# A change to a kernel

A Trainium2 kernel in Tile. Each change is traced through the code before it is run; then its result is given, and at the end why.

## The inputs

From the reference program:

~~~python
D_MODEL = 1024
BATCH = 1
SEQ = 512
DEPTH = 1
HEAD_DIM = 64
POOL_WINDOWS = (2, 4, 8, 16)
POOL_WIDTH = D_MODEL // 4
POOL_GROUP = POOL_WIDTH // len(POOL_WINDOWS)
RWKV_WIDTH = 3 * D_MODEL // 8
RWKV_HEADS = RWKV_WIDTH // HEAD_DIM
DECAY_LORA = 64
ICLR_LORA = 64
GATE_LORA = 128
VRES_LORA = 32
RWKV_GN_EPS = 64e-5
RWKV_COLS = 3 * RWKV_WIDTH + DECAY_LORA + ICLR_LORA + GATE_LORA
MLSTM_WIDTH = D_MODEL - POOL_WIDTH - RWKV_WIDTH
MLSTM_HEADS = MLSTM_WIDTH // HEAD_DIM
MLSTM_CONV = 4
MLSTM_CHUNK = 64
MLSTM_COLS = 4 * MLSTM_WIDTH + 2 * MLSTM_HEADS
D_MIX = POOL_WIDTH + RWKV_WIDTH + MLSTM_WIDTH
D_IN = POOL_WIDTH + RWKV_COLS + MLSTM_COLS
N_EXPERTS = 32
TOP_K = 4
D_FF = D_MODEL
SWIGLU_LIMIT = 7.0
SWIGLU_ALPHA = 1.702
MOE_BLOCK = 256
LN_EPS = 1e-5
DEEPNORM_ALPHA = (2 * DEPTH) ** 0.25
DEEPNORM_BETA = (8 * DEPTH) ** -0.25
kernel_name = 'hybrid_pool_rwkv7_mlstm_moe_deepnorm'
F32 = jnp.float32
~~~

The reference program's inputs, by name, type and shape:

~~~text
x: float32 [1, 512, 1024]
w_in: float32 [1, 1024, 3212]
pool_w: float32 [1, 4, 64, 64]
pool_scale: float32 [1, 256]
rwkv_mu: float32 [1, 1408]
rwkv_w0: float32 [1, 384]
rwkv_w2: float32 [1, 64, 384]
rwkv_a0: float32 [1, 384]
rwkv_a2: float32 [1, 64, 384]
rwkv_g2: float32 [1, 128, 384]
rwkv_kk_scale: float32 [1, 384]
rwkv_ka: float32 [1, 384]
rwkv_rk: float32 [1, 6, 64]
rwkv_lnx_g: float32 [1, 384]
rwkv_lnx_b: float32 [1, 384]
rwkv_v0: float32 [0, 384]
rwkv_v1: float32 [0, 1024, 32]
rwkv_v2: float32 [0, 32, 384]
mlstm_conv_w: float32 [1, 4, 768]
mlstm_conv_b: float32 [1, 768]
mlstm_b_i: float32 [1, 6]
mlstm_b_f: float32 [1, 6]
mlstm_norm_g: float32 [1, 384]
w_out: float32 [1, 1024, 1024]
ln1_g: float32 [1, 1024]
ln1_b: float32 [1, 1024]
router_w: float32 [1, 1024, 32]
router_b: float32 [1, 32]
w_gate_up: float32 [1, 32, 1024, 2048]
b_gate_up: float32 [1, 32, 2048]
w_down: float32 [1, 32, 1024, 1024]
b_down: float32 [1, 32, 1024]
ln2_g: float32 [1, 1024]
ln2_b: float32 [1, 1024]
~~~

## The kernel

This version passes the check below. Parts that the changes do not touch are left out, as marked.

~~~python
import math
from contextlib import ExitStack
import numpy as np
import concourse.bass as bass
import concourse.tile as tile
from concourse import mybir
import concourse._compat as _compat
def _warn_once_fixed(msg, *args, **kwargs):
    kwargs.pop("level", None)
_compat.warn_once_per_call_stack = _warn_once_fixed
_compat.log.warn_once_per_call_stack = _warn_once_fixed
try:
    bass.log.warn_once_per_call_stack = _warn_once_fixed
except Exception:
    pass
F32 = mybir.dt.float32
F32R = mybir.dt.float32r
BF = mybir.dt.bfloat16
I32 = mybir.dt.int32
U32 = mybir.dt.uint32
AF = mybir.ActivationFunctionType
OP = mybir.AluOpType
AX = mybir.AxisListType
PSUM = bass.MemoryType.PSUM
DRAM = bass.MemoryType.DRAM
T, D, NT, NK = 512, 1024, 4, 8
NE, FF = 32, 1024
KAPPA = math.exp(-0.5)
ALPHA = 2.0 ** 0.25
CAP = 96
OB = 104
PADROWS = 128
CONST_W = {}
def _consts():
    P = np.arange(128)
    cols = {}
    cols["ident"] = np.eye(128)
    strict = (P[:, None] < P[None, :]).astype(np.float64)
    incl = (P[:, None] <= P[None, :]).astype(np.float64)
    cols["mask2"] = np.concatenate([strict, incl], 1)
    cols["mneg"] = np.where(incl > 0, 0.0, -1e30)
    cols["bd1"] = (P[:, None] // 64 == P[None, :] // 64).astype(np.float64)
    sel = np.zeros((128, 3, 128))
    for j in range(3):
        for q in range(128):
            sel[2 * j + q // 64, j, q] = 1.0
    cols["sel"] = sel.reshape(128, 384)
    rc = np.zeros((128, 2, 16))
    rp = np.zeros((128, 2))
    for j in range(2):
        for h in range(2):
            w = (2, 4, 8, 16)[2 * j + h]
            rc[64 * h:64 * h + 64, j, :] = 1.0 / np.minimum(np.arange(16) + 1, w)
            rp[64 * h:64 * h + 64, j] = 1.0 / w
    cols["rc"] = rc.reshape(128, 32)
    cols["rp"] = rp
    cols["iota32"] = np.tile(np.arange(32)[None], (128, 1))
    cols["iota96"] = np.tile(np.arange(CAP)[None], (128, 1))
    cols["tok"] = P[:, None] + 128 * np.arange(4)[None] - T
    cols["pad"] = T + P[:, None]
    cols["cq"] = np.stack([P // 64, P // 32], 1)
    cols["bsel0"] = P[:, None] % 64 - P[None, :] // 64
    cols["bsel2"] = P[:, None] - P[None, :] // 32
    cols["bd2"] = (P[:, None] // 64 == np.arange(2)[None]).astype(np.float64)
    at, parts = {}, []
    n = 0
    for k, a in cols.items():
        at[k] = (n, a.shape[1])
        n += a.shape[1]
        parts.append(a)
    return np.concatenate(parts, 1).astype(np.float32), at
CONSTS, CAT = _consts()
PROWS = [("mu", 11), ("w0", 3), ("a0", 3), ("kks", 3), ("ka", 3), ("rk", 3),
# ... lines 74 to 78 left out
NPR = _n
SLOTS = {k: (2064 if k in "tuws" else 2048, n) for k, n in dict(x=2, y=1, z=1, r=4, l=1, m=4, b=1, t=1, u=1, w=1, s=1, c=1, q=1, k=1).items()}
WC = 536
EARLY, LATE = (0, 1, 5, 6, 7), (2, 3, 4)
RING = "rrrxxbrummmwstmyzqkc"
class Trunk:
    def __init__(self, ctx, tc, a):
        self.ctx, self.tc, self.nc, self.a = ctx, tc, tc.nc, a
    def setup(self):
        nc, tc, a = self.nc, self.tc, self.a
        self.cp = cp = self.ctx.enter_context(tc.tile_pool(name="const", bufs=1))
        self.dp = self.ctx.enter_context(tc.tile_pool(name="dram", bufs=1, space=DRAM))
        self.ident = cp.tile([128, 128], F32, name="ident")
        nc.sync.dma_start(self.ident, a["consts"][:, 0:128])
        self.C = cp.tile([128, CONSTS.shape[1] - 128], F32, name="cst")
        self.c = {k: self.C[:, o - 128:o - 128 + n] for k, (o, n) in CAT.items() if k != "ident"}
        e = cp.tile([128, 2], F32, name="eps")
        self.eps = {v: e[:, q:q + 1] for q, v in enumerate((1e-5, 64e-5))}
        for v, col in self.eps.items():
            nc.vector.memset(col, v)
        self.wd = self.dp.tile([6, T], F32, name="wd")
        self.tab = self.dp.tile([NE * 512, 2], F32, name="tab")
        self.hd = self.dp.tile([T + PADROWS, D], F32, name="hd")
        self.yd = self.dp.tile([T + PADROWS, D], F32, name="yd")
    def params(self):
        nc, a, cp = self.nc, self.a, self.sp
        prow = cp.tile([NPR, 128], F32, name="prow")
# ... lines 106 to 114 left out
        self.pc = cp.tile([128, NPR], F32, name="pcol")
        nc.vector.tensor_copy(self.pc, p[:, :NPR])
        self.omm = cp.tile([128, 11], F32, name="omm")
        nc.vector.tensor_scalar(self.omm, self.col("mu", 0, 11), -1.0, 1.0, OP.mult, OP.add)
        self.half = cp.tile([128, 9], F32, name="half")
        for i, key in enumerate(("w0", "a0", "ka")):
            nc.vector.tensor_scalar(self.half[:, 3 * i:3 * i + 3], self.col(key, 0, 3), 0.5, None, OP.mult)
    def slot(self, tag, name, dt=F32):
        n, bufs = SLOTS[tag]
        return self.gp.tile([128, n], dt, name=name, tag=tag, bufs=bufs)
    def col(self, key, j, n=1):
        return self.pc[:, PAT[key] + j:PAT[key] + j + n]
    def bank(self, tag="ps"):
        return self.ps.tile([128, 512], F32, name=tag, tag=tag, bufs=4 if tag == "ps" else 2)
    def split(self, src, hi, lo, eng=None):
        nc = self.nc
        self.hi_ins = nc.scalar.activation(hi, src, AF.Copy)
        return (eng or nc.vector).tensor_tensor(lo, src, hi, OP.subtract)
    def wtiles(self, k, n):
        return [self.wp.tile([128, WC], dt, name=nm, tag=nm, bufs=self.wbufs[nm])[:, :k * n].rearrange("p (k c) -> p k c", k=k)
                for nm, dt in (("wraw", F32), ("whi", F32R), ("wlo", F32R))]
    def bcast(self, t, src, n):
        return self.nc.scalar.dma_start(t, bass.AP(tensor=src.tensor, offset=src.offset, ap=[[0, 128], [1, n]]))
# ... lines 138 to 157 left out
    def load_w(self, c0, n, m, eng=None):
        src = self.a["w_in"].rearrange("(k p) c -> p k c", p=128)
        out = []
        for q in range(0, NK, m):
            raw, hi, lo = self.wtiles(m, n)
            self.nc.sync.dma_start(raw, src[:, q:q + m, c0:c0 + n])
            self.split(raw, hi, lo, eng)
            out += [(hi[:, k], lo[:, k]) for k in range(m)]
        return out
    def inproj_T(self, c0, eng=None):
        nc = self.nc
        w = self.load_w(c0, 128, 4, eng) if c0 != 1408 else self.w0
        p = self.bank("pi")
        for k in range(NK):
            xh, xl = self.xhi[k // 4][:, k % 4], self.xlo[k // 4][:, k % 4]
            hi, lo = w[k]
            nc.tensor.matmul(p, hi, xh, start=(k == 0), stop=False)
            nc.tensor.matmul(p, hi, xl, start=False, stop=False)
            nc.tensor.matmul(p, lo, xh, start=False, stop=(k == NK - 1))
        return p
    def ml_vo(self):
# ... lines 179 to 212 left out
        for i in range(NT):
            V = self.V1[:, i, :, 0:64]
            mean = self.sp.tile([128, 6], F32, name="vmean", bufs=2)
# ... lines 216 to 238 left out
    def ml_gates(self, gt):
        nc = self.nc
        bias = self.sp.tile([6, 2], F32, name="gbias")
        ps = []
        for q, b in enumerate(("mlstm_b_i", "mlstm_b_f")):
            b = self.a[b]
            nc.sync.dma_start(bias[:, q:q + 1], bass.AP(tensor=b.tensor, offset=b.offset, ap=[[1, 6], [1, 1]]))
            p = self.bank()
            for i in range(NT):
                nc.tensor.transpose(p[0:6, 128 * i:128 * i + 128], gt[:, i, 6 * q:6 * q + 6], self.ident)
            ps.append(p)
        ig, fg = (z[0:6, 1536:2048] for z in self.sqk)
        g, m, QT = self.wdad[0:6], self.cv[0:6, 1024:1536], self.cv[:, 1536:2048]
        ab = u = QT[0:6]
        w = fg
        v4 = lambda x: x.rearrange("p (i t) -> p i t", i=4)
        nc.gpsimd.memset(QT, 0.0)
        nc.gpsimd.memset(m, 1.0)
        nc.gpsimd.memset(v4(m)[:, :, 0:1], 0.0)
        nc.scalar.activation(ig, ps[0][0:6], AF.Identity, bias=bias[:, 0:1])
        nc.scalar.activation(fg, ps[1][0:6], AF.Identity, bias=bias[:, 1:2])
# ... lines 260 to 266 left out
        nc.vector.tensor_tensor(w, g, m, OP.subtract)
        nc.sync.dma_start(self.wd, w)
        nc.vector.tensor_tensor(v4(QT[32:38]), v4(u), v4(w)[:, :, 127:128].to_broadcast([6, 4, 128]), OP.add)
        nc.vector.tensor_copy(QT[64:70, 0:128], w[:, 0:128])
        nc.vector.tensor_tensor(v4(QT[64:70])[:, 1:4], v4(w)[:, 1:4], v4(m)[:, 0:3, 127:128].to_broadcast([6, 3, 128]), OP.add)
        nc.vector.tensor_scalar(QT[96:102], m, -1.0, None, OP.mult)
        nc.scalar.activation(QT[32:38], QT[32:38], AF.Exp)
        nc.scalar.activation(QT[64:70], QT[64:70], AF.Exp)
        nc.scalar.activation(QT[96:102], QT[96:102], AF.Exp)
        self.gate_rows = QT
        wl = self.wl = g[:, 0:4]
        nc.vector.tensor_copy(wl, v4(QT[64:70])[:, :, 127])
    def ml_decays(self):
        nc, QT = self.nc, self.gate_rows
        p = self.bank("pm")
        for j in range(3):
            nc.tensor.matmul(p[:, 4 * j:4 * j + 4], self.c["sel"][0:6, j * 128:j * 128 + 128], self.wl, start=True, stop=True)
        self.cdec = self.sp.tile([128, 3, 4], F32, name="cdec")
        nc.vector.tensor_copy(self.cdec, p[:, :12].rearrange("p (j i) -> p j i", j=3))
        p = self.bank("pm")
        for i in range(NT):
            nc.tensor.transpose(p[:, i * 128:i * 128 + 128], QT[:, i * 128:i * 128 + 128], self.ident)
        self.Q = self.sp.tile([128, 4, 4, 6], F32, name="Q")
        nc.vector.tensor_copy(self.Q, p.rearrange("p (i q r) -> p i q r", i=4, q=4)[:, :, :, 0:6])
    def ml_ready(self):
        self.ml_decays()
        nc = self.nc
        self.mlc = [self.slot(n, "mlc") for n in "cz"]
        self.Cb = [z[:, 1536:1926].rearrange("p (j v) -> p j v", j=3) for z in self.sqk]
        self.CF = self.sV1[:, 1560:1950].rearrange("p (j v) -> p j v", j=3)
        for z in self.sqk:
            nc.gpsimd.memset(z[:, 1536:1926], 0.0)
    def ml_scores(self, i):
# ... lines 300 to 303 left out
        DW = s[0][:, 0:768].rearrange("p (h t) -> p h t", h=6)
        ke = s[1].rearrange("p (h v) -> p h v", h=6)
        nc.sync.dma_start(DW, bass.AP(tensor=self.wd.tensor, offset=self.wd.offset + i * 128, ap=[[0, 128], [T, 6], [1, 128]]))
        nc.vector.tensor_tensor(DW, DW, c["mneg"].unsqueeze(1).to_broadcast([128, 6, 128]), OP.add)
        for h in range(6):
            self.exp_ins = nc.scalar.activation(DW[:, h], DW[:, h], AF.Exp, bias=self.Q[:, i, 0, h:h + 1])
# ... lines 310 to 316 left out
        if i < NT - 1:
            pk = self.bank("pi")
            for j in range(3):
                nc.tensor.transpose(pk[:, j * 128:j * 128 + 128], self.k2[j][:, t], self.ident)
            nc.vector.tensor_tensor(ke, pk[:, :384].rearrange("p (h c) -> p h c", h=6),
                                    self.Q[:, i, 1].unsqueeze(2).to_broadcast([128, 6, 64]), OP.mult)
        return s
    def ml_state(self, i, s, st):
        nc = self.nc
        t = slice(i * 128, i * 128 + 128)
        DW = s[0][:, 0:768].rearrange("p (h t) -> p h t", h=6)
# ... lines 328 to 359 left out
    def ml_out(self, i, s):
# ... lines 361 to 365 left out
        mrs = self.sp.tile([128, 4, 6], F32, name="mrs", bufs=2)
# ... lines 367 to 371 left out
        nc.vector.reduce_sum(v, y, axis=AX.X)
# ... lines 373 to 379 left out
    def rsqrt(self, y, v, eps, t):
        nc = self.nc
        i = nc.scalar.activation(y, v, AF.Sqrt, bias=self.eps[eps])
        if self.exp_ins is not None:
            self.after(i, self.exp_ins)
        nc.vector.reciprocal(y, y)
        nc.vector.scalar_tensor_tensor(t, v, eps, y, OP.add, OP.mult)
        nc.vector.scalar_tensor_tensor(t, t, -0.5, y, OP.mult, OP.mult)
        nc.vector.scalar_tensor_tensor(y, t, 1.5, y, OP.add, OP.mult)
    def head_norm(self, src, dst, eps):
        nc, sm = self.nc, self.sp
        st = sm.tile([128, 6, 6], F32, name="bst", bufs=2)
        mv = sm.tile([128, 6, 2], F32, name="bmv", bufs=2)
        rs = sm.tile([128, 4, 6], F32, name="brs", bufs=2)
        for h in range(6):
            nc.vector.bn_stats(st[:, h], src[:, h])
            nc.vector.bn_aggr(mv[:, h], st[:, h])
        self.rsqrt(rs[:, 1], mv[:, :, 1], eps, rs[:, 2])
        nc.vector.scalar_tensor_tensor(rs[:, 3], mv[:, :, 0], -1.0, rs[:, 1], OP.mult, OP.mult)
        for h in range(6):
            nc.scalar.activation(dst[:, h], src[:, h], AF.Identity, bias=rs[:, 3, h:h + 1], scale=rs[:, 1, h:h + 1])
# ... lines 401 to 432 left out
    def shift_mix(self, p, j, dst):
        nc = self.nc
        nc.scalar.activation(dst, p, AF.Copy, scale=self.omm[:, j:j + 1])
        nc.vector.scalar_tensor_tensor(dst[:, 1:], p[:, :T - 1], self.col("mu", j), dst[:, 1:], OP.mult, OP.add)
    def rwkv_lora(self):
# ... lines 438 to 443 left out
        self.wdad, self.gd = s[:, 768:1280], s[:, 1280:1792]
        self.one = self.sp.tile([128, 4, 129], BF, name="one")
# ... lines 446 to 460 left out
        self.bon = self.sp.tile([128, NT, 3, 2], F32, name="bon")
        self.bonT = self.sp.tile([128, 512], F32, name="bonT")
        nc.gpsimd.memset(self.bonT, 0.0)
        self.Fs = self.sp.tile([128, 3, NT], F32, name="Fs")
        self.M, self.Yrk = [], []
        sm = [self.slot("m", f"M{i}") for i in range(NT)]
# ... lines 467 to 476 left out
    def rwkv_prep(self, j):
        nc, c = self.nc, self.c
        h = self.half
        def proj(n):
            return self.inproj_T(256 + {"r": 0, "k": 384, "v": 768}[n] + 128 * j, nc.gpsimd if j else None)
# ... lines 482 to 484 left out
        kt, at, bt, u = s1[:, 0:512], s1[:, 1548:2060], nr, kk
        v4 = lambda x: x.rearrange("p (i t) -> p i t", i=4)
# ... lines 487 to 493 left out
        mid = self.sp.tile([128, 4, 1], F32, name="mid", bufs=2)
# ... lines 495 to 528 left out
        def flip(src, dst, eng):
            p = self.bank()
            for i in range(NT):
                nc.tensor.transpose(p[:, i * 128:(i + 1) * 128], src[:, i * 128:(i + 1) * 128], self.ident)
            (nc.scalar.activation(dst, p.rearrange("p (i c) -> p i c", i=NT), AF.Copy) if eng else
             nc.vector.tensor_copy(dst, p.rearrange("p (i c) -> p i c", i=NT)))
# ... lines 535 to 550 left out
    def rwkv_scores(self, j, first=False):
        nc, c = self.nc, self.c
        at, bt, kt, cj = self.pj[j]
# ... lines 554 to 567 left out
        for i in range(NT):
            ti = slice(i * 128, i * 128 + 128)
            tm = self.sp.tile([128, 2, 2, 128], F32, name="mkv", tag="mkv", bufs=2)
# ... lines 571 to 592 left out
    def rwkv_base(self):
# ... lines 594 to 599 left out
        md, xd = (self.dp.tile([128, 24, 32], F32, name=n) for n in ("md", "xd"))
# ... lines 601 to 625 left out
    def after(self, ins, what, how=mybir.DependencyClass.NoSync):
        self.tc.add_manual_dep(ins.ins, what.ins.name, mybir.DependencyInfo(how, mybir.DependencyReason.DATA),
                               reason="storage")
# ... lines 629 to 631 left out
        self.XT, self.X = [], []
# ... lines 633 to 661 left out
    def rwkv_inv(self, i):
        nc = self.nc
        put = nc.vector.tensor_copy
        X, XT, M, R = self.X[i], self.XT[i], self.M[i][0], self.R[i]
        xtc, xc = (z[:, 6 * i:6 * i + 6] for z in self.base_out)
        W = R.rearrange("p h c -> p (h c)").rearrange("p (k h c) -> p k h c", k=2, h=6)
        m = M.rearrange("p h t -> p (h t)")
        AT = m[:, 0:384].rearrange("p (j t) -> p j t", j=3)
        U = m[:, 384:768].rearrange("p (h v) -> p h v", h=6)
        YB = self.yb[:, 384 * i:384 * i + 384].rearrange("p (h v) -> p h v", h=6)
        q6 = lambda z, n=192: z[:, :n].rearrange("p (h s) -> p h s", h=6)
        YA = q6(self.yb[:, 1536 + 192 * i:]) if i < 2 else q6(self.ys[:, 192 * (i - 2):])
# ... lines 674 to 717 left out
    def rwkv_chain(self, i, st, w):
        nc = self.nc
        W, AT, U = w
        yrk = self.Yrk[i]
        if i == 0:
            U = W[:, 1]
# ... lines 724 to 743 left out
        py = self.bank()
# ... lines 745 to 752 left out
    def rwkv_bonus(self):
        nc = self.nc
        for i in range(NT):
            b = self.Vt[:, i]
            bon = self.bon[:, i].rearrange("p j h -> p (j h)")
            d = nc.gpsimd.tensor_tensor(b.rearrange("p (h v) -> p h v", h=6), b.rearrange("p (h v) -> p h v", h=6),
                                    bon.unsqueeze(2).to_broadcast([128, 6, 64]), OP.mult)
            for x in self.x_ins.values():
                self.after(d, x)
            nc.gpsimd.tensor_tensor(b, b, self.lnxb, OP.add)
    def rwkv_post(self, i):
        nc = self.nc
        yf = self.Yrk[i]
        y = yf.rearrange("p (h v) -> p h v", h=6)
        self.head_norm(y, y, 64e-5)
        p = self.bank()
        nc.tensor.matmul(p[:, :384], self.gd[:, i * 128:(i + 1) * 128], self.g2t, start=True, stop=True)
        nc.vector.tensor_tensor(yf, yf, self.lnxg, OP.mult)
        nc.vector.tensor_tensor(yf, yf, self.Vt[:, i], OP.add)
        nc.vector.tensor_tensor(yf, yf, p[:, :384], OP.mult)
        return yf
    def prod3(self, o, x, w, first, last):
        nc = self.nc
        nc.tensor.matmul(o, x[0], w[0], start=first, stop=False)
        nc.tensor.matmul(o, x[0], w[1], start=False, stop=False)
        nc.tensor.matmul(o, x[1], w[0], start=False, stop=last)
    def out_weights(self):
        nc = self.nc
        w = [self.slot(n, f"wo{q}", F32R) for q, n in enumerate("xxbmmm")]
        self.mr = [self.slot(n, "mr", F32R)[:, :2048] for n in "ws"]
        at = [(z[:, 1024 * q:1024 * q + 512], z[:, 1024 * q + 512:1024 * q + 1024]) for z in w for q in range(2)]
        self.wo = [[None] * NK for _ in range(2)]
        for n, (z, k) in enumerate([(z, k) for ks in (EARLY, LATE) for z in range(2) for k in ks]):
            raw, hi, lo = (v[:, 0] for v in self.wtiles(1, 512)) if n < 4 else (self.wraw(), *at[n - 4])
            self.ring_ins = nc.sync.dma_start(raw, self.a["w_out"][k * 128:k * 128 + 128, 512 * z:512 * z + 512])
            self.split(raw, hi, lo, nc.gpsimd)
            self.after(self.hi_ins, self.xt_ins)
            self.wo[z][k] = (hi, lo)
    def wraw(self):
        return self.wp.tile([128, WC], F32, name="wraw", tag="wraw", bufs=self.wbufs["wraw"])[:, :512]
    def residual(self):
        nc = self.nc
        self.res = []
        for q in range(2):
            s = self.slot("yq"[q], f"res{q}")
            for j in range(2):
                r = s[:, j * 1024:j * 1024 + 1024]
                d = nc.sync.dma_start(r, self.a["x"][(2 * q + j) * 128:(2 * q + j + 1) * 128])
                self.after(d, self.inv_ins)
                self.res.append(r)
    def out_proj(self, i, y, ks):
        nc = self.nc
        t = slice(i * 128, i * 128 + 128)
        o, n = (0, 5) if ks is EARLY else (1280, 3)
        hi, lo = (self.mr[i % 2][:, o + 128 * n * q:o + 128 * n * (q + 1)].rearrange("p (k t) -> p k t", k=n) for q in range(2))
        if ks is EARLY:
            for k, src in ((0, self.Yp[0][i]), (1, self.Yp[1][i])):
                nc.scalar.activation(hi[:, k], src, AF.Copy)
                nc.gpsimd.tensor_tensor(lo[:, k], src, hi[:, k], OP.subtract)
        p = self.bank("pi")
        for k in range(3):
            nc.tensor.transpose(p[:, k * 128:k * 128 + 128], y[:, k * 128:k * 128 + 128], self.ident)
        self.split(p[:, :384].rearrange("p (k t) -> p k t", k=3), hi[:, n - 3:], lo[:, n - 3:])
        r = self.res[i]
        for z in range(2):
            c = slice(512 * z, 512 * z + 512)
            p = self.bank()
            for q, k in enumerate(ks):
                self.prod3(p, [hi[:, q], lo[:, q]], self.wo[z][k], q == 0, q == n - 1)
            if ks is EARLY:
                nc.vector.scalar_tensor_tensor(r[:, c], r[:, c], ALPHA, p, OP.mult, OP.add)
            else:
                nc.vector.tensor_tensor(r[:, c], r[:, c], p, OP.add)
        if ks is LATE:
            self.layer_norm(self.sp, r, self.lng, self.lnb)
            nc.scalar.dma_start(self.hd[t], r)
    def norm_params(self):
        nc, sp = self.nc, self.sp
        z = sp.tile([128, 2, 2, 128], F32, name="mkv", tag="mkv", bufs=2).rearrange("p a b c -> p (a b c)")
        self.lg = z[:, 0:128].rearrange("p (i e) -> p i e", i=NT)
        self.mk = z[:, 128:256].rearrange("p (i e) -> p i e", i=NT)
        self.v8 = z[:, 256:288].rearrange("p (i e) -> p i e", i=NT)
        self.sm = z[:, 288:292]
        self.val = z[:, 292:308].rearrange("p (i k) -> p i k", i=NT)
        self.G = sp.tile([128, 2, 2, 128], F32, name="mkv", tag="mkv", bufs=2).rearrange("p a b c -> p (a b) c")[:, :, 0:96]
        self.i8 = sp.tile([128, NT, 8], U32, name="i8")
        s = self.slot("t", "ln1")
        self.lng, self.lnb = s[:, 0:1024], s[:, 1024:2048]
        for t, n in ((self.lng, "ln1_g"), (self.lnb, "ln1_b")):
            src = self.a[n]
            d = nc.scalar.dma_start(t, bass.AP(tensor=src.tensor, offset=src.offset, ap=[[0, 128], [1, D]]))
            self.after(d, self.ml_ins)
        s = self.slot("z", "slots")
        self.S = s[:, 0:1536].rearrange("p (i k s) -> p i k s", i=4, k=4)
        self.lt = [s[:, 1536 + 128 * q:1664 + 128 * q] for q in range(2)]
        self.rw = s[:, 1792:2048].rearrange("p (k e) -> p k e", k=NK)
        nc.sync.dma_start(self.rw, self.a["router_w"].rearrange("(k p) e -> p k e", p=128))
        self.rb = self.sp.tile([128, NE], F32, name="rb")
        self.bcast(self.rb, self.a["router_b"], NE)
    def bias_loads(self):
        nc, b, g = self.nc, self.a["b_down"], self.a["b_gate_up"]
        src = lambda q, w: bass.AP(tensor=g.tensor, offset=g.offset + 1024 * q, ap=[[2048, NE], [w, 1024 // w], [1, w]])
        self.braw = [self.wraw()[0:96] for _ in range(2)]
        for q in range(2):
            nc.sync.dma_start(self.braw[q], bass.AP(tensor=b.tensor, offset=b.offset + 512 * q, ap=[[0, 3], [D, NE], [1, 512]]))
        s = self.slot("u", "braw")
        self.graw = [s[:, 512 * q:512 * q + 512] for q in range(3)]
        for q in range(2):
            for h in range(2):
                nc.sync.dma_start(self.graw[q][64 * h:64 * h + 64], src(q, 512))
        for q in range(2):
            nc.sync.dma_start(self.graw[2][:, 256 * q:256 * q + 256], src(q, 256))
    def biases(self):
        nc = self.nc
        self.bdn = self.slot("k", "bdn", F32R)
        for q, raw in enumerate(self.braw):
            hi = self.bdn[0:96, 512 * q:512 * q + 512]
            nc.scalar.activation(hi, raw, AF.Copy)
            nc.gpsimd.tensor_tensor(hi[64:96], raw[64:96], hi[64:96], OP.subtract)
        s = self.slot("l", "mb", F32R)
        z = [s[:, 512 * q:512 * q + 512] for q in range(4)]
        self.b0, self.b2 = z[0:2], z[2:4]
        for n, raw in enumerate(self.graw):
            nc.scalar.activation(z[n], raw, AF.Copy)
            if n < 2:
                nc.gpsimd.tensor_tensor(z[n][64:128], raw[64:128], z[n][64:128], OP.subtract)
            else:
                nc.gpsimd.tensor_tensor(z[3], raw, z[2], OP.subtract)
    def layer_norm(self, sm, r, g, b):
        nc = self.nc
        st = sm.tile([128, 2, 6], F32, name="lst", bufs=2)
        mv = sm.tile([128, 8], F32, name="lmv", bufs=2)
        for q in range(2):
            nc.vector.bn_stats(st[:, q], r[:, 512 * q:512 * q + 512])
        nc.vector.bn_aggr(mv[:, 0:2], st)
        self.rsqrt(mv[:, 3:4], mv[:, 1:2], 1e-5, mv[:, 4:5])
        nc.vector.scalar_tensor_tensor(mv[:, 5:6], mv[:, 0:1], -1.0, mv[:, 3:4], OP.mult, OP.mult)
        for q in range(2):
            c = slice(512 * q, 512 * q + 512)
            nc.scalar.activation(r[:, c], r[:, c], AF.Identity, bias=mv[:, 5:6], scale=mv[:, 3:4])
            nc.vector.tensor_tensor(r[:, c], r[:, c], g[:, c], OP.mult)
            nc.gpsimd.tensor_tensor(r[:, c], r[:, c], b[:, c], OP.add)
    def route_logits(self, i):
        nc, sp, c = self.nc, self.sp, self.c
        r = self.res[i]
        if i == 0:
            self.hT = self.slot("m", "hT")
        hT = self.hT[:, 1024 * (i % 2):1024 * (i % 2) + 1024].rearrange("p (k t) -> p k t", k=NK)
        for q in range(2):
            p = self.bank()
            for k in range(4):
                nc.tensor.transpose(p[:, k * 128:k * 128 + 128], r[:, (4 * q + k) * 128:(4 * q + k) * 128 + 128], self.ident)
            nc.scalar.activation(hT[:, 4 * q:4 * q + 4], p.rearrange("p (k t) -> p k t", k=4), AF.Copy)
        p = self.bank("pm")
        for k in range(NK):
            o = 32 * (k % 4)
            nc.tensor.matmul(p[o:o + 32, 0:128], self.rw[:, k], hT[:, k], start=(k < 4), stop=(k >= 4))
        lt = self.lt[i % 2]
        nc.vector.tensor_copy(lt, p[:, 0:128])
        nc.tensor.transpose(p[:, 128:256], lt, self.ident)
        nc.vector.reduce_sum(self.lg[:, i], p[:, 128:256].rearrange("p (c e) -> p e c", c=4), axis=AX.X)
    def route_slots(self, i0, i1):
        nc, sp, c = self.nc, self.sp, self.c
        if i0 == 0:
            z = self.slot("c", "ohv")
            self.oh = z[:, 0:512].rearrange("p (i k e) -> p i k e", i=4, k=4)
            self.V = z[:, 512:1536].rearrange("p (i k c) -> p i k c", i=4, k=4)
        n, t = i1 - i0, slice(i0, i1)
        i4 = lambda x: x.rearrange("p i k e -> p (i k) e")
        oh, V, S = i4(self.oh[:, t]), i4(self.V[:, t]), i4(self.S[:, t])
        lg, v8, i8, sm = self.lg[:, t], self.v8[:, t], self.i8[:, t], self.sm[:, t]
        nc.vector.tensor_tensor(lg, lg, self.rb.unsqueeze(1).to_broadcast([128, n, NE]), OP.add)
        for i in range(i0, i1):
            nc.vector.max(self.v8[:, i], self.lg[:, i])
            nc.vector.max_index(self.i8[:, i], self.v8[:, i], self.lg[:, i])
        idx, gate, dest = (self.ro[:, q, t] for q in range(3))
        flat = lambda x: x.rearrange("p i k -> p (i k)")
        wide = lambda x, m: flat(x).unsqueeze(2).to_broadcast([128, 4 * n, m])
        nc.vector.tensor_copy(idx, i8[:, :, 0:4])
        nc.vector.tensor_tensor(oh, c["iota32"].unsqueeze(1).to_broadcast([128, 4 * n, NE]), wide(idx, NE), OP.is_equal)
        nc.vector.reduce_sum(self.mk[:, t], self.oh[:, t].rearrange("p i k e -> p i e k"), axis=AX.X)
        nc.vector.tensor_copy(self.mkb[:, t], self.mk[:, t])
        p = self.bank("pi")
        for i in range(i0, i1):
            o = p[:, NE * i:NE * i + NE]
            for ii in range(i):
                nc.tensor.matmul(o, self.onesb, self.mkb[:, ii], start=(ii == 0), stop=False)
            nc.tensor.matmul(o, self.trib, self.mkb[:, i], start=(i == 0), stop=True)
        nc.vector.tensor_tensor(gate, v8[:, :, 0:4], v8[:, :, 0:1].to_broadcast([128, n, 4]), OP.subtract)
        nc.scalar.activation(gate, gate, AF.Exp)
        V0, V1 = V[:, :, 0:32], V[:, :, 32:64]
        pb = p[:, NE * i0:NE * i1].rearrange("p (i e) -> p i e", i=n).unsqueeze(2).to_broadcast([128, n, 4, NE])
        nc.vector.tensor_tensor(self.V[:, t, :, 0:32], self.oh[:, t], pb, OP.mult)
        nc.vector.reduce_sum(flat(dest), V0, axis=AX.X)
        nc.vector.tensor_tensor(S, c["iota96"].unsqueeze(1).to_broadcast([128, 4 * n, CAP]), wide(dest, CAP), OP.is_equal)
        nc.vector.reduce_sum(sm, gate, axis=AX.X)
        nc.vector.reciprocal(sm, sm)
        nc.vector.tensor_tensor(gate, gate, sm.unsqueeze(2).to_broadcast([128, n, 4]), OP.mult)
        nc.gpsimd.tensor_tensor(V1, oh, wide(gate, NE), OP.mult)
        val = self.val[:, t]
        nc.vector.tensor_tensor(val, c["tok"][:, t].unsqueeze(2).to_broadcast([128, n, 4]), dest, OP.subtract)
        nc.vector.tensor_tensor(V0, oh, wide(val, NE), OP.mult)
        p = self.bank()
        for k in range(4 * n):
            nc.tensor.matmul(p[0:CAP, 0:64], S[:, k], V[:, k], start=(k == 0), stop=(k == 4 * n - 1))
        nc.vector.tensor_tensor(self.tt, p[0:CAP, 0:64], self.tt, OP.add)
    def out_init(self, i):
        nc = self.nc
        r = self.res[i]
        G = self.G[:, i]
# ... lines 963 to 966 left out
        GT = self.sp.tile([96, 128], F32R, name="GT", bufs=2)
# ... lines 968 to 975 left out
    def routing_setup(self):
        nc, sp, c = self.nc, self.sp, self.c
        self.onesb = sp.tile([128, 128], BF, name="onesb")
        nc.gpsimd.memset(self.onesb, 1.0)
        self.trib = sp.tile([128, 128], BF, name="trib")
        nc.vector.tensor_copy(self.trib, c["mask2"][:, 0:128])
        self.mkb = sp.tile([128, NT, NE], BF, name="mkb")
        self.ro = self.cp.tile([128, 3, NT, 4], F32, name="ro")
        self.tt = sp.tile([CAP, 64], F32, name="tt")
# ... lines 985 to 990 left out
    def tables(self):
        nc, cp, c = self.nc, self.cp, self.c
        self.gidx = cp.tile([CAP, NE], I32, name="gidx")
        self.sidx = cp.tile([128, 2, NE], I32, name="sidx")
        self.gate = cp.tile([128, 2, NE], F32, name="gate")
        nc.vector.tensor_copy(self.gidx, self.tt[:, 0:32])
        p = self.bank()
        for g, n in enumerate((64, 32)):
            for o in range(0, 128, n):
                nc.tensor.matmul(p[o:o + n, 64 * g:64 * g + 64], self.ident[0:CAP, 64 * g:64 * g + n], self.tt, start=True, stop=True)
        for g in range(2):
            o = 64 * g
            nc.vector.tensor_scalar(self.sidx[:, g], p[:, o:o + 32], 2.0 + 2 * g, c["cq"][:, g:g + 1], OP.mult, OP.add)
            nc.vector.tensor_copy(self.gate[:, g], p[:, o + 32:o + 64])
        p = self.bank()
        for i in range(NT):
            nc.tensor.matmul(p[:, :NE], self.onesb, self.mkb[:, i], start=(i == 0), stop=(i == NT - 1))
        self.cnti = cp.tile([128, NE], I32, name="cnti")
        nc.vector.tensor_copy(self.cnti, p[:, :NE])
        self.mxi = cp.tile([128, 1], I32, name="mxi")
        mx = self.sp.tile([128, 1], F32, name="mx")
        nc.vector.reduce_max(mx, p[:, :NE], axis=AX.X)
        nc.vector.tensor_copy(self.mxi, mx)
    def moe_pools(self, ctx):
        tc = self.tc
        self.nchunk = 0
        self.mw = ctx.enter_context(tc.tile_pool(name="moe", bufs=1, reuse_waits="tile"))
        self.mps = ctx.enter_context(tc.tile_pool(name="mps", bufs=1, space=PSUM))
    def chunk(self):
        tag = RING[self.nchunk % len(RING)]
        self.nchunk += 1
        return self.slot(tag, "wc")[:, 0:2048], self.ring_ins if self.nchunk <= len(RING) else None
    def load(self, dst, src, gate):
        i = self.nc.sync.dma_start(dst, src)
        if gate is not None:
            self.after(i, gate)
    def load_gu(self, e):
        out = []
        for k in range(NK):
            w, gate = self.chunk()
            self.load(w, self.a["w_gate_up"][e, k * 128:(k + 1) * 128], gate)
            out.append(w)
        return out
    def load_dn(self, e):
        out = []
        for k in range(0, NK, 2):
            w, gate = self.chunk()
            self.load(w.rearrange("p (k c) -> p k c", k=2), self.a["w_down"][e, k * 128:(k + 2) * 128].rearrange("(k p) c -> p k c", p=128), gate)
            out += [w[:, 0:1024], w[:, 1024:2048]]
        return out
    def expert_gather(self, e):
        x = self.mw.tile([128, D], F32, name="xg", bufs=2)
        self.nc.gpsimd.indirect_dma_start(out=x[0:CAP], out_offset=None, in_=self.hd,
                                          in_offset=bass.IndirectOffsetOnAxis(ap=self.gidx[:, e:e + 1], axis=0))
        return x
    def tbank(self):
        return self.mps.tile([128, 512], F32, name="tr", tag="tr", bufs=3)
    def expert_xT(self, e, x):
        nc = self.nc
        xT = self.mw.tile([128, NK, CAP], F32, name="xT", bufs=2)
        for q in range(2):
            p = self.tbank()
            for k in range(4):
                nc.tensor.transpose(p[:, k * CAP:k * CAP + CAP], x[0:CAP, (4 * q + k) * 128:(4 * q + k) * 128 + 128], self.ident[0:CAP, 0:CAP])
            nc.scalar.activation(xT[:, 4 * q:4 * q + 4], p[:, :4 * CAP].rearrange("p (k t) -> p k t", k=4), AF.Copy)
        sel = self.mw.tile([128, 2, 128], F32R, name="sel", bufs=2)
        nc.vector.tensor_scalar(sel[:, 0], self.c["bsel0"], 2.0 * e, None, OP.is_equal)
        nc.vector.tensor_scalar(sel[:, 1], self.c["bsel2"], 4.0 * e, None, OP.is_equal)
        return xT, sel
    def gu(self, xT, sel):
        p = [self.mps.tile([128, 512], F32, name=f"gu{q}") for q in range(3)]
        mm = self.nc.tensor.matmul
        for q in range(2):
            mm(p[q], sel[:, 0], self.b0[q], start=True, stop=False)
            mm(p[2], sel[:, 1], self.b2[q], start=(q == 0), stop=False)
        return p
    def gu_mm(self, p, k, xT, w):
        mm = self.nc.tensor.matmul
        w4 = w.rearrange("p (s c f) -> p c s f", s=2, c=4)
        def low():
            for q in range(2):
                for h in range(2):
                    mm(p[q][64 * h:64 * h + 64], xT[:, k, 0:64], w[:, 1024 * q + 512 * h:1024 * q + 512 * h + 512], start=False, stop=(k == NK - 1))
        def high():
            for c in range(4):
                mm(p[2][32 * c:32 * c + 32], xT[:, k, 64:96], w4[:, c], start=False, stop=(k == NK - 1))
        for f in ((high, low) if k % 2 else (low, high)):
            f()
    def swiglu(self, p):
        nc = self.nc
        t = self.mw.tile([128, 2304], F32, name="glu")
        sg, ln, out = t[:, 0:768], t[:, 768:1536], t[:, 1536:2304]
        for o, n, g, l in ((0, 512, p[0], p[1]), (512, 256, p[2][:, 0:256], p[2][:, 256:512])):
            c = slice(o, o + n)
            nc.vector.tensor_scalar(out[:, c], g, 7.0, None, OP.min)
            nc.scalar.activation(sg[:, c], out[:, c], AF.Sigmoid, scale=1.702)
            nc.vector.tensor_scalar(ln[:, c], l, 7.0, -7.0, OP.min, OP.max)
            nc.vector.scalar_tensor_tensor(out[:, c], ln[:, c], 1.0, out[:, c], OP.add, OP.mult)
            nc.vector.tensor_tensor(out[:, c], out[:, c], sg[:, c], OP.mult)
        return out
    def swiglu_T(self, t):
        nc = self.nc
        aT = self.mw.tile([128, 6, 128], F32, name="aT")
        for z0, n in ((0, 4), (4, 2)):
            p = self.tbank()
            for z in range(n):
                nc.tensor.transpose(p[:, z * 128:z * 128 + 128], t[:, (z0 + z) * 128:(z0 + z) * 128 + 128], self.ident)
            nc.scalar.activation(aT[:, z0:z0 + n], p[:, 0:128 * n].rearrange("p (z t) -> p z t", z=n), AF.Copy)
        return aT
    def dn(self, e, aT, wd):
        nc, mm = self.nc, self.nc.tensor.matmul
        p0 = self.mps.tile([128, 512], F32, name="dn0")
        p2 = self.mps.tile([128, 512], F32, name="dn2")[:, 0:256]
        for k in range(NK):
            def low():
                for h in range(2):
                    mm(p0[64 * h:64 * h + 64], aT[:, k % 4, 64 * (k // 4):64 * (k // 4) + 64], wd[k][:, 512 * h:512 * h + 512], start=(k == 0), stop=(k == NK - 1))
            def high():
                for c in range(4):
                    mm(p2[32 * c:32 * c + 32], aT[:, 4 + k % 2, 32 * (k // 2):32 * (k // 2) + 32], wd[k][:, 256 * c:256 * c + 256], start=(k == 0), stop=(k == NK - 1))
# ... lines 1111 to 1113 left out
        for g, p in enumerate((p0, p2)):
            n = 512 >> g
            o = self.mw.tile([128, n], F32, name=f"eo{g}")
# ... lines 1117 to 1147 left out
    def overflow(self):
        nc, tc = self.nc, self.tc
        most = nc.values_load(self.mxi[0:1, 0:1], min_val=0, max_val=T)
        with tc.If(most > CAP):
            with ExitStack() as ctx:
                pool = ctx.enter_context(tc.tile_pool(name="ov", bufs=1))
                wp = ctx.enter_context(tc.tile_pool(name="ovw", bufs=4))
                ps = ctx.enter_context(tc.tile_pool(name="ovp", bufs=1, space=PSUM))
                one = pool.tile([1, OB], F32, name="one1")
# ... lines 1157 to 1163 left out
    def overflow_table(self, pool):
        nc, c = self.nc, self.c
        v = pool.tile([NE, 512, 2], F32, name="otab")
# ... lines 1167 to 1169 left out
        pay = pool.tile([128, NT, 4, 2], F32, name="opay")
        at = pool.tile([128, NT, 4], I32, name="oat")
# ... lines 1172 to 1178 left out
    def overflow_block(self, pool, wp, ps, one, e, s0):
        nc, a = self.nc, self.a
        de = bass.ds(e, 1)
        tb = pool.tile([OB, 2], F32, name="otb")
        nc.sync.dma_start(tb, self.tab.rearrange("(e s) c -> e s c", e=NE)[de, s0:s0 + OB].rearrange("o s c -> (o s) c"))
        ti = pool.tile([OB, 1], I32, name="oti")
        nc.vector.tensor_copy(ti, tb[:, 0:1])
        x = pool.tile([OB, D], F32, name="ox")
        nc.gpsimd.indirect_dma_start(out=x, out_offset=None, in_=self.hd, in_offset=bass.IndirectOffsetOnAxis(ap=ti[:, 0:1], axis=0))
        bb = pool.tile([1, 2 * D], F32, name="obb")
        nc.sync.dma_start(bb, a["b_gate_up"][de])
        def flip(src, name):
            dst = pool.tile([128, NK, OB], F32, name=name)
            for q in range(2):
                p = ps.tile([128, 512], F32, name="otr", tag="otr", bufs=2)
                for k in range(4):
                    nc.tensor.transpose(p[:, k * OB:k * OB + OB], src[:, (4 * q + k) * 128:(4 * q + k) * 128 + 128], self.ident[0:OB, 0:OB])
                nc.vector.tensor_copy(dst[:, 4 * q:4 * q + 4], p[:, :4 * OB].rearrange("p (k t) -> p k t", k=4))
            return dst
        def product(xT, w, n, b):
            p = [ps.tile([OB, 512], F32, name=f"op{q}") for q in range(n // 512)]
            for k in range(NK):
                wt = wp.tile([128, 2 * D], F32, name="ow")[:, :n]
                nc.sync.dma_start(wt, w[de, k * 128:(k + 1) * 128].rearrange("o p c -> (o p) c"))
                for q in range(n // 512):
                    nc.tensor.matmul(p[q], xT[:, k], wt[:, 512 * q:512 * q + 512], start=(k == 0), stop=(b is None and k == NK - 1))
            if b is not None:
                for q in range(n // 512):
                    nc.tensor.matmul(p[q], one, b[:, 512 * q:512 * q + 512], start=False, stop=True)
            return p
        p = product(flip(x, "oxT"), a["w_gate_up"], 2 * D, bb)
        act = pool.tile([OB, D], F32, name="oact")
        sg = pool.tile([OB, 512], F32, name="osg")
        ln = pool.tile([OB, 512], F32, name="oln")
# ... lines 1213 to 1220 left out
        o = pool.tile([OB, D], F32, name="oo")
        for q in range(2):
            nc.vector.tensor_scalar(o[:, 512 * q:512 * q + 512], p[q], tb[:, 1:2], None, OP.mult)
        nc.gpsimd.indirect_dma_start(out=self.yd, out_offset=bass.IndirectOffsetOnAxis(ap=ti[:, 0:1], axis=0),
                                     in_=o, in_offset=None, compute_op=OP.add)
    def tail(self, out):
        nc, tc, a = self.nc, self.tc, self.a
        self.exp_ins = None
        with tc.tile_pool(name="tail", bufs=1, reuse_waits="tile") as tp:
            g = tp.tile([128, D], F32, name="g2")
            b = tp.tile([128, D], F32, name="b2")
            self.bcast(g, a["ln2_g"], D)
            self.bcast(b, a["ln2_b"], D)
            for i in range(NT):
                t = slice(i * 128, i * 128 + 128)
                r = tp.tile([128, D], F32, name="yt", bufs=4)
                nc.sync.dma_start(r, self.yd[t])
                self.layer_norm(tp, r, g, b)
                (nc.scalar if i % 2 else nc.sync).dma_start(out[t], r)
def trunk(tc, a, out):
    nc = tc.nc
    with ExitStack() as ctx:
# ... lines 1243 to 1245 left out
        with ExitStack() as c0:
            t.gp = c0.enter_context(tc.tile_pool(name="gp", bufs=1))
            with ExitStack() as c1:
                t.wp = c1.enter_context(tc.tile_pool(name="wp", bufs=1))
                t.sp = c1.enter_context(tc.tile_pool(name="small", bufs=1))
                t.ps = c1.enter_context(tc.tile_pool(name="psum", bufs=1, space=PSUM))
# ... lines 1252 to 1292 left out
                for i in range(NT):
                    t.out_proj(i, ym[i], EARLY)
                yr = [t.rwkv_post(i) for i in range(NT)]
                t.norm_params()
                t.biases()
                for i in range(NT):
                    t.out_proj(i, yr[i], LATE)
                for i in range(NT):
                    t.route_logits(i)
                t.route_slots(0, 3)
                t.route_slots(3, 4)
                t.tables()
# ... lines 1305 to 1311 left out
NAMES = ['x', 'w_in', 'pool_w', 'pool_scale', 'rwkv_mu', 'rwkv_w0', 'rwkv_w2', 'rwkv_a0', 'rwkv_a2', 'rwkv_g2',
         'rwkv_kk_scale', 'rwkv_ka', 'rwkv_rk', 'rwkv_lnx_g', 'rwkv_lnx_b', 'mlstm_conv_w', 'mlstm_conv_b',
         'mlstm_b_i', 'mlstm_b_f', 'mlstm_norm_g', 'w_out', 'ln1_g', 'ln1_b', 'router_w', 'router_b',
         'w_gate_up', 'b_gate_up', 'w_down', 'b_down', 'ln2_g', 'ln2_b']
def kernel(**inputs):
    import concourse.bacc as bacc
    from concourse.bass_utils import run_bass_kernel_spmd
    nc = bacc.Bacc("TRN2", target_bir_lowering=False, num_devices=1)
    arrays = {n: np.ascontiguousarray(np.asarray(inputs[n])[0]) for n in NAMES}
    arrays["consts"] = CONSTS
    args = {n: nc.dram_tensor(n, a.shape, mybir.dt.from_np(a.dtype), kind="ExternalInput").ap() for n, a in arrays.items()}
    out = nc.dram_tensor("out", (T, D), F32, kind="ExternalOutput").ap()
    with tile.TileContext(nc) as tc:
        trunk(tc, args, out)
    r = run_bass_kernel_spmd(nc, [arrays], core_ids=[0])
    return r.results[0]["out"].reshape(1, T, D)
~~~

## The check

Each version is built for the chip and then run in the instruction-level simulator with its race detector on. The run must end, and the outputs must be finite and agree with the reference within bounds. A version can fail by a data race, a semaphore race, a deadlock, NaN or inf, wrong values, a read of memory that it has not written, or a refusal by the build. The simulator fills memory that was never written with NaN and refuses most reads of bytes that still belong to an earlier tile. Tile gives a tile its slot at its first write; tiles of one tag take their slots in the order in which the code first writes them, while other ready work may be reordered; a deadlock over slots is found when the kernel is built.

## Change 1, to the kernel above

~~~diff
--- before.py
+++ after.py
@@ -40,11 +40,11 @@
     cols["mask2"] = np.concatenate([strict, incl], 1)
     cols["mneg"] = np.where(incl > 0, 0.0, -1e30)
     cols["bd1"] = (P[:, None] // 64 == P[None, :] // 64).astype(np.float64)
-    sel = np.zeros((128, 3, 128))
+    sel = np.zeros((128, 128))
     for j in range(3):
         for q in range(128):
-            sel[2 * j + q // 64, j, q] = 1.0
-    cols["sel"] = sel.reshape(128, 384)
+            sel[32 * j + 2 * j + q // 64, q] = 1.0
+    cols["sel"] = sel
     rc = np.zeros((128, 2, 16))
     rp = np.zeros((128, 2))
     for j in range(2):
@@ -274,13 +274,14 @@
         nc.scalar.activation(QT[64:70], QT[64:70], AF.Exp)
         nc.scalar.activation(QT[96:102], QT[96:102], AF.Exp)
         self.gate_rows = QT
-        wl = self.wl = g[:, 0:4]
-        nc.vector.tensor_copy(wl, v4(QT[64:70])[:, :, 127])
+        self.wl = self.wdad[0:96, 0:12]
+        nc.vector.memset(self.wl, 0.0)
+        for j in range(3):
+            nc.vector.tensor_copy(self.wl[32 * j:32 * j + 6, 4 * j:4 * j + 4], v4(QT[64:70])[:, :, 127])
     def ml_decays(self):
         nc, QT = self.nc, self.gate_rows
         p = self.bank("pm")
-        for j in range(3):
-            nc.tensor.matmul(p[:, 4 * j:4 * j + 4], self.c["sel"][0:6, j * 128:j * 128 + 128], self.wl, start=True, stop=True)
+        nc.tensor.matmul(p[:, 0:12], self.c["sel"][0:96], self.wl, start=True, stop=True)
         self.cdec = self.sp.tile([128, 3, 4], F32, name="cdec")
         nc.vector.tensor_copy(self.cdec, p[:, :12].rearrange("p (j i) -> p j i", j=3))
         p = self.bank("pm")
@@ -824,8 +825,10 @@
             else:
                 nc.vector.tensor_tensor(r[:, c], r[:, c], p, OP.add)
         if ks is LATE:
-            self.layer_norm(self.sp, r, self.lng, self.lnb)
-            nc.scalar.dma_start(self.hd[t], r)
+            self.mv[i] = self.ln_stats(self.sp, r)
+    def norm_rows(self, i):
+        self.ln_apply(self.res[i], self.mv[i], self.lng, self.lnb)
+        self.nc.scalar.dma_start(self.hd[i * 128:i * 128 + 128], self.res[i])
     def norm_params(self):
         nc, sp = self.nc, self.sp
         z = sp.tile([128, 2, 2, 128], F32, name="mkv", tag="mkv", bufs=2).rearrange("p a b c -> p (a b c)")
@@ -849,6 +852,24 @@
         nc.sync.dma_start(self.rw, self.a["router_w"].rearrange("(k p) e -> p k e", p=128))
         self.rb = self.sp.tile([128, NE], F32, name="rb")
         self.bcast(self.rb, self.a["router_b"], NE)
+        self.mv = [None] * NT
+        gb, col, rwb, sums, ones = self.lt[0][0:16], self.lt[1][:, 0:16], s[:, 0:256], s[:, 256:320], s[:, 512:640]
+        for q, n in enumerate(("ln1_g", "ln1_b")):
+            nc.sync.dma_start(gb[8 * q:8 * q + 8], self.a[n].rearrange("(k p) -> k p", p=128))
+        nc.gpsimd.memset(ones, 1.0)
+        p = self.bank("pm")
+        nc.tensor.transpose(p[:, 0:16], gb, self.ident[0:16, 0:16])
+        nc.vector.tensor_copy(col, p[:, 0:16])
+        wide = lambda x: x.unsqueeze(2).to_broadcast([128, NK, NE])
+        rwb = rwb.rearrange("p (k e) -> p k e", k=NK)
+        nc.gpsimd.tensor_tensor(rwb, self.rw, wide(col[:, 8:16]), OP.mult)
+        nc.gpsimd.tensor_tensor(self.rw, self.rw, wide(col[:, 0:8]), OP.mult)
+        nc.vector.reduce_sum(sums[:, 0:32], rwb.rearrange("p k e -> p e k"), axis=AX.X)
+        nc.vector.reduce_sum(sums[:, 32:64], self.rw.rearrange("p k e -> p e k"), axis=AX.X)
+        p = self.bank("pm")
+        nc.tensor.matmul(p[:, 0:64], ones, sums, start=True, stop=True)
+        nc.vector.tensor_tensor(self.rb, p[:, 0:32], self.rb, OP.add)
+        nc.vector.scalar_tensor_tensor(self.rw, p[:, 32:64].unsqueeze(1).to_broadcast([128, NK, NE]), -1.0 / D, self.rw, OP.mult, OP.add)
     def bias_loads(self):
         nc, b, g = self.nc, self.a["b_down"], self.a["b_gate_up"]
         src = lambda q, w: bass.AP(tensor=g.tensor, offset=g.offset + 1024 * q, ap=[[2048, NE], [w, 1024 // w], [1, w]])
@@ -878,15 +899,18 @@
                 nc.gpsimd.tensor_tensor(z[n][64:128], raw[64:128], z[n][64:128], OP.subtract)
             else:
                 nc.gpsimd.tensor_tensor(z[3], raw, z[2], OP.subtract)
-    def layer_norm(self, sm, r, g, b):
+    def ln_stats(self, sm, r):
         nc = self.nc
         st = sm.tile([128, 2, 6], F32, name="lst", bufs=2)
-        mv = sm.tile([128, 8], F32, name="lmv", bufs=2)
+        mv = sm.tile([128, 8], F32, name="lmv", bufs=4)
         for q in range(2):
             nc.vector.bn_stats(st[:, q], r[:, 512 * q:512 * q + 512])
         nc.vector.bn_aggr(mv[:, 0:2], st)
         self.rsqrt(mv[:, 3:4], mv[:, 1:2], 1e-5, mv[:, 4:5])
         nc.vector.scalar_tensor_tensor(mv[:, 5:6], mv[:, 0:1], -1.0, mv[:, 3:4], OP.mult, OP.mult)
+        return mv
+    def ln_apply(self, r, mv, g, b):
+        nc = self.nc
         for q in range(2):
             c = slice(512 * q, 512 * q + 512)
             nc.scalar.activation(r[:, c], r[:, c], AF.Identity, bias=mv[:, 5:6], scale=mv[:, 3:4])
@@ -911,6 +935,7 @@
         nc.vector.tensor_copy(lt, p[:, 0:128])
         nc.tensor.transpose(p[:, 128:256], lt, self.ident)
         nc.vector.reduce_sum(self.lg[:, i], p[:, 128:256].rearrange("p (c e) -> p e c", c=4), axis=AX.X)
+        nc.vector.scalar_tensor_tensor(self.lg[:, i], self.lg[:, i], self.mv[i][:, 3:4], self.rb, OP.mult, OP.add)
     def route_slots(self, i0, i1):
         nc, sp, c = self.nc, self.sp, self.c
         if i0 == 0:
@@ -921,7 +946,6 @@
         i4 = lambda x: x.rearrange("p i k e -> p (i k) e")
         oh, V, S = i4(self.oh[:, t]), i4(self.V[:, t]), i4(self.S[:, t])
         lg, v8, i8, sm = self.lg[:, t], self.v8[:, t], self.i8[:, t], self.sm[:, t]
-        nc.vector.tensor_tensor(lg, lg, self.rb.unsqueeze(1).to_broadcast([128, n, NE]), OP.add)
         for i in range(i0, i1):
             nc.vector.max(self.v8[:, i], self.lg[:, i])
             nc.vector.max_index(self.i8[:, i], self.v8[:, i], self.lg[:, i])
@@ -1235,7 +1259,7 @@
                 t = slice(i * 128, i * 128 + 128)
                 r = tp.tile([128, D], F32, name="yt", bufs=4)
                 nc.sync.dma_start(r, self.yd[t])
-                self.layer_norm(tp, r, g, b)
+                self.ln_apply(r, self.ln_stats(tp, r), g, b)
                 (nc.scalar if i % 2 else nc.sync).dma_start(out[t], r)
 def trunk(tc, a, out):
     nc = tc.nc
@@ -1295,10 +1319,12 @@
                 yr = [t.rwkv_post(i) for i in range(NT)]
                 t.norm_params()
                 t.biases()
-                for i in range(NT):
-                    t.out_proj(i, yr[i], LATE)
-                for i in range(NT):
-                    t.route_logits(i)
+                for i in range(NT + 1):
+                    if i < NT:
+                        t.out_proj(i, yr[i], LATE)
+                    if i:
+                        t.route_logits(i - 1)
+                        t.norm_rows(i - 1)
                 t.route_slots(0, 3)
                 t.route_slots(3, 4)
                 t.tables()
~~~

### Trace

1. Hunks, in order.
 - `_consts`: `sel` shrinks from 384 to 128 columns, with rows `34*j + q//64` set.
 - `ml_gates`: `self.wl` becomes `self.wdad[0:96, 0:12]`, zeroed and then filled in three 6-row blocks.
 - `ml_decays`: one matmul into `p[:, 0:12]` of a "pm" bank replaces three.
 - `out_proj` LATE now only takes statistics, kept in `self.mv[i]`. `norm_rows` applies them and stores to `self.hd`.
 - `norm_params`: scratch in the slot of tag "z", two "pm" banks, and rewrites of `self.rw` and `self.rb`.
 - `layer_norm` is split in two, with "lmv" raised from 2 to 4 buffers.
 - `route_logits` scales by rstd and adds `self.rb`; `route_slots` drops its bias add.
 - `tail` calls both halves. `trunk` interleaves LATE projection, logits and `norm_rows`.

2. Does the one-matmul selection give the same decays? `sel[k, q]` is 1 at k = 34j + q//64: 0 or 1 for j=0, 34 or 35 for j=1, 68 or 69 for j=2. `wl` columns 4j..4j+3 are nonzero only in rows 32j..32j+5. For j=1, q=70, row 35 is wl row 32+3, head 3 = 2*1+1. Rows 1 and 69 hold zero in columns 4..7. For j=2, row 68 is 64+4, head 4. The old row was 2j+q//64, so the values match. All 96 rows are written by `nc.vector.memset(self.wl, 0.0)`, so no NaN meets a zero weight.

3. Are those operands legal? The memset starts at partition 0. The copies write 6 partitions starting at 0, 32 and 64, from partition 64, with one SBUF input each. Each source `v4(QT[64:70])[:, :, 127]` is [6,4], as is each destination. The matmul has K=96, M=128, N=12, all fp32, within one bank.

4. Does the wider `wl` destroy live data? It covers columns 0..11 of `g` and rows 6..95 of `wdad`. `g` is last read, in the printed lines, by `nc.vector.tensor_tensor(w, g, m, OP.subtract)`, before the memset; `u`, `w` and `m` live elsewhere. Rows 6..95 held the decay and iclr projections. `ml_gates` already overwrites rows 0..5 over all 512 columns, so the decay half must be dead by then. The readers in `rwkv_prep` and the call site are left out; nothing printed reads the iclr half later. Some residual risk stays here.

5. Do constants still line up? `CAT` comes from `a.shape[1]`, and `self.C` is sized from `CONSTS.shape[1] - 128`. The load of `self.C` and any other use of "sel" are in left-out lines; the printed uses agree. This frees 1024 bytes per partition; two more "lmv" buffers of 32 bytes cost 64. Space shrinks.

6. `norm_params` scratch. `gb` is `lt[0][0:16]`, shape [16,128]; two DMAs fill rows 0..7 and 8..15 with `ln1_g` and `ln1_b` as [8,128]. All 16 rows are written before the transpose. Its output `p[:, 0:16]` is [128,16] with identity [16,16]: consistent. `col[p, k]` is g[128k+p] and `col[p, 8+k]` is b[128k+p], matching `rw`'s "(k p) e -> p k e". `rwb` is columns 0..255, `sums` 256..319, `ones` 512..639, `lt` 1536..1791, `rw` 1792..2047: disjoint. GpSimd operands are all in SBUF, as required, since the Trainium skill's PSUM page bars it from PSUM.

7. Is `rw` overwritten before `rwb` uses the original? `rwb` is computed first and the in-place multiply by g follows; Tile orders the write after the read. `sums[:, 0:32]` is the per-partition part of b·W and `sums[:, 32:64]` that of g·W. The all-ones matmul puts the totals in every partition. `rb` then becomes rb + b·W, and `rw` becomes g·W − colsum/1024. The last instruction takes one PSUM input, `p[:, 32:64]` broadcast over 8, and one SBUF input; the same PSUM page allows VectorE one PSUM tensor. Legal.

8. Is the folded formula right? Sum over d of x·(gW − colsum/D) equals Σx·gW − mean·colsum, which is Σ(x−mean)·gW. Times rstd plus (rb + b·W) is the router on the normalised row. `mv[:, 3:4]` is rstd after `rsqrt`. In `route_logits` the second transpose puts tokens on partitions, so `self.lg[:, i]` is [128 tokens, 32] and `mv[i]` has the same tokens. The bias is added once, since `route_slots` lost its line. Rounding differs only at fp32 level, with no large mean printed to cancel.

9. Does everything read the right form of `res[i]`? Trips: i=0 does out_proj(0); i=1 does out_proj(1), logits(0), norm_rows(0); i=2 does out_proj(2), logits(1), norm_rows(1); i=4 does logits(3), norm_rows(3). Each `route_logits` transposes the raw row before `ln_apply` changes it, with the order kept by Tile. `hd` gets the normalised row, and `out_init` follows.

10. Do the held statistics exhaust "lmv"? mv[0] is live from trip 0 to trip 1, mv[1] from trip 1 to trip 2: about two at a time, four slots. If work runs ahead, still only four tiles exist. "lst" dies inside `ln_stats`. In `tail`, each lmv dies in the same iteration.

11. Can the earlier `hT` deadlock on tag "m"? There are four slots. M0..M3 came first, then `wo3`, `wo4`, `wo5` (weights n = 10..15, the LATE ones), then `hT`. `hT` is now first written while the LATE weights are still needed, so it must take the fourth slot, released by an M tile. 4 = 3 + 1 suffices if M tiles are finished. Where `Yrk` lives is left out. If it lay inside M3, its release would be the transposes of out_proj(3). Those need only a "pi" bank, freed by the split of out_proj(1), which needs `mr[1]` and no `hT`. The split of out_proj(2) needs `mr[0]`, free after out_proj(0)'s matmuls. No cycle either way. Two halves of `hT` alternate by `i % 2`, with Tile ordering reuse.

12. PSUM tags. "ps" order becomes proj(1) z0, z1, logits(0) q0, q1, proj(2) z0, z1, with four slots. A logits bank waiting on `hT` does not block step 11's transposes, which use "pi". `norm_params` takes two "pm" banks one after the other, the first freed by the copy to `col`. Total banks remain 4+2+2 = 8.

13. Undefined names: `self.mv = [None] * NT` is set in `norm_params`, called before the LATE loop. `layer_norm` has no printed caller left. The local `t` in `out_proj` is merely unused.

14. Weighing. No fault was found. The riskiest accesses are the 96-row `wl` over `wdad`, closed as far as printed by `g = self.wdad[0:6]` already destroying that buffer's projections, and the earlier first write of `hT`, closed by the four "m" slots against three weights. The forecast is a pass, with doubt only for left-out lines.

Verdict before the run: it passes the check (chance of passing: 86 in 100).

### Result

The version passed the check.

## Why change 1 passed

A near version failed with a data race:

~~~text
PsumBankConflict: PSUM bank conflict (core 0): PE WRITE(pm_2068) and the earlier PE WRITE(pm_2068) both use PSUM bank 6, partitions 0-31, and nothing orders them: the earlier instruction is PE instruction #981 and engine PE is only synchronized with PE instructions through #953. PSUM collision: two Tensor Engine matmuls from different row tiles (stationary operands at SBUF partitions 0 and 32, tiling mode 32x128) write the same PSUM bank quadrant (partitions 0-127 and 0-127) without ordering. The PE array runs different row tiles of one tiling mode concurrently; on trn2 this is NRT error 1004 (PSUM_COLLISION) at 4 or more fp32 columns per matmul and silently wrong sums at 1-2 columns.
[cut]
~~~

From that version to this one:

~~~diff
--- before.py
+++ after.py
@@ -275,12 +275,12 @@
         nc.scalar.activation(QT[96:102], QT[96:102], AF.Exp)
         self.gate_rows = QT
-        self.wl = self.wdad[:, 0:4]
+        self.wl = self.wdad[0:96, 0:12]
+        nc.vector.memset(self.wl, 0.0)
         for j in range(3):
-            nc.vector.tensor_copy(self.wl[32 * j:32 * j + 6], v4(QT[64:70])[:, :, 127])
+            nc.vector.tensor_copy(self.wl[32 * j:32 * j + 6, 4 * j:4 * j + 4], v4(QT[64:70])[:, :, 127])
     def ml_decays(self):
         nc, QT = self.nc, self.gate_rows
         p = self.bank("pm")
-        for j in range(3):
-            nc.tensor.matmul(p[:, 4 * j:4 * j + 4], self.c["sel"][32 * j:32 * j + 6], self.wl[32 * j:32 * j + 6], start=True, stop=True)
+        nc.tensor.matmul(p[:, 0:12], self.c["sel"][0:96], self.wl, start=True, stop=True)
         self.cdec = self.sp.tile([128, 3, 4], F32, name="cdec")
         nc.vector.tensor_copy(self.cdec, p[:, :12].rearrange("p (j i) -> p j i", j=3))
~~~

The place most likely to break is the "pm" bank in `ml_decays`. The change spreads the gate rows over partitions 0, 32 and 64, yet contracts them in one matmul: `nc.tensor.matmul(p[:, 0:12], self.c["sel"][0:96], self.wl, start=True, stop=True)`. One instruction writes all 12 columns, so no second row tile competes for the bank.

The near version issued three matmuls on `[32 * j:32 * j + 6]`. Their stationary operands start at partitions 0, 32 and 64, and each writes four fp32 columns of one bank over all 128 partitions. The message names partitions 0 and 32 in mode 32x128. The PSUM page of the Trainium skill and the message give the same rule: writes from different row tiles of one tiling mode to one bank and quadrant must be ordered. Disjoint columns do not help. Queue order is not enough here.

The kernel before the change also issued three matmuls, but all read `[0:6]` from partition 0, hence one row tile.

Each column of `sel` now has a one in all three blocks, so the wide contraction needs zeros in each block's rows outside its own four columns. `nc.vector.memset(self.wl, 0.0)` supplies them, and each copy fills only columns `4 * j:4 * j + 4`. The rows between the blocks meet zeros in `sel` and need only be finite. `sel` has a one in row 34j + q//64, so column block j picks heads 2j and 2j+1, as before.

The trace in hindsight. The forecast was right. Step 2 decided the values and is sound. Step 3 saw K=96 and one bank, but never asked about row tiles, the hazard the near run exposed; its reasons cover the danger only in part. Step 14 is false where it says `g = self.wdad[0:6]` was "already destroying that buffer's projections": `g` covers 6 of 128 rows, and rows 6 to 95 are newly overwritten, in columns 0 to 11. Step 4 stated that extent correctly, and said that the readers in `rwkv_prep` and the call site are left out, so it could not close the question for rows 6 to 95. Step 11 could not see where `Yrk` lives, and argued its case on a supposition. The pass settles for the build and simulator that the `wdad` overwrite did no harm within the bounds and that the earlier `hT` write causes no slot deadlock. No run on a chip is shown.

To carry over. When small matmuls sharing a PSUM bank are moved to operands at different 32-partition starts, check whether they become different row tiles writing one bank and quadrant. If one wider contraction replaces them, check that each block is zero outside its own columns and that every row between the blocks is written with a finite value.
